# A change to a kernel

A Trainium2 kernel in raw Bass. Each change is traced through the code before it is run; then its result is given, and at the end why.

## The inputs

From the reference program:

~~~python
D_MODEL = 1024
BATCH = 1
SEQ = 2048
DEPTH = 1
CHUNK = 64
NORM_EPS = 1e-6
L2_EPS = 1e-6
CONV_WIDTH = D_MODEL // 2
CONV_K = 3
HGRN_HEADS = 4
HGRN_DK = 128
HGRN_DV = 128
HGRN_WIDTH = HGRN_HEADS * HGRN_DK
GDN_QK_HEADS = 4
GDN_V_HEADS = 8
GDN_DK = 128
GDN_DV = 128
GDN_CONV_K = 4
GDN_QK_WIDTH = GDN_QK_HEADS * GDN_DK
GDN_V_WIDTH = GDN_V_HEADS * GDN_DV
N_BRANCHES = 3
IN_SPLITS = (CONV_WIDTH, CONV_WIDTH, CONV_WIDTH, CONV_WIDTH,
             HGRN_WIDTH, HGRN_WIDTH, HGRN_HEADS * HGRN_DV, HGRN_HEADS * HGRN_DV,
             GDN_QK_WIDTH, GDN_QK_WIDTH, GDN_V_WIDTH, GDN_V_HEADS, GDN_V_HEADS, GDN_V_WIDTH,
             N_BRANCHES * D_MODEL)
IN_COLS = sum(IN_SPLITS)
MIN_F = 1e-30
kernel_name = "hybrid_conv_hgrn2_gdn_gated_merge"
_drawn_inputs = setup_inputs
def setup_inputs(seed: int = 0) -> dict:
    key = jax.random.key(seed)
    ks = jax.random.split(key, 16)
    f32 = jnp.float32
    nrm = lambda k, shape, scale: jax.random.normal(k, shape, f32) * scale
    dt = jnp.exp(jax.random.uniform(ks[7], (DEPTH, GDN_V_HEADS), f32, np.log(1e-3), np.log(1e-1)))
    return {
        "x": nrm(ks[0], (BATCH, SEQ, D_MODEL), 1.0),
        "norm_w": 1.0 + nrm(ks[1], (DEPTH, D_MODEL), 0.02),
        "w_in": nrm(ks[2], (DEPTH, D_MODEL, IN_COLS), D_MODEL ** -0.5),
        "b_gate": nrm(ks[3], (DEPTH, N_BRANCHES * D_MODEL), 0.1),
        "conv_a": nrm(ks[4], (DEPTH, CONV_K, CONV_WIDTH), CONV_K ** -0.5),
        "conv_c": nrm(ks[5], (DEPTH, GDN_CONV_K, 2 * GDN_QK_WIDTH + GDN_V_WIDTH), GDN_CONV_K ** -0.5),
        "a_log": jnp.log(jax.random.uniform(ks[6], (DEPTH, GDN_V_HEADS), f32, 1.0, 16.0)),
        "dt_bias": dt + jnp.log(-jnp.expm1(-dt)),
        "lower_bounds": nrm(ks[8], (DEPTH, HGRN_WIDTH), 0.5),
        "hgrn_norm_w": 1.0 + nrm(ks[9], (DEPTH, HGRN_DV), 0.02),
        "gdn_norm_w": 1.0 + nrm(ks[10], (DEPTH, GDN_DV), 0.02),
        "w_out_a": nrm(ks[11], (DEPTH, CONV_WIDTH, D_MODEL), CONV_WIDTH ** -0.5),
        "w_out_b": nrm(ks[12], (DEPTH, HGRN_HEADS * HGRN_DV, D_MODEL), (HGRN_HEADS * HGRN_DV) ** -0.5),
        "w_out_c": nrm(ks[13], (DEPTH, GDN_V_WIDTH, D_MODEL), GDN_V_WIDTH ** -0.5),
        "w_o": nrm(ks[14], (DEPTH, D_MODEL, D_MODEL), D_MODEL ** -0.5),
        "final_norm_w": 1.0 + nrm(ks[15], (D_MODEL,), 0.02),
    }
def setup_inputs(seed=0):
    import zlib
    import numpy as np
    out = dict(_drawn_inputs(seed))
    spreads = {}
    factors = {'norm_w': 3.089,
     'b_gate': 3.016,
     'hgrn_norm_w': 8.0,
     'gdn_norm_w': 8.0,
     'final_norm_w': 2.861}
    for name, (base, spread) in spreads.items():
        noise = np.random.default_rng([zlib.crc32(name.encode()), seed]).standard_normal(out[name].shape)
        drawn = base * np.exp(spread * noise) if base else spread * noise
        out[name] = __import__('jax').numpy.asarray(drawn.astype(out[name].dtype))
    for name, factor in factors.items():
        out[name] = (out[name] * factor).astype(out[name].dtype)
    return out
~~~

## The kernel

This version passes the check below. Parts that the changes do not touch are left out, as marked.

~~~python
from contextlib import ExitStack
import concourse.bass as bass
from concourse import mybir
F32 = mybir.dt.float32
F32R = mybir.dt.float32r
I32 = mybir.dt.int32
ALU = mybir.AluOpType
ACT = mybir.ActivationFunctionType
P = 128
LEVELS = P.bit_length() - 1
BLK = 512
EPS = 1e-6
MIN_F = 1e-30
F_SPLIT = 2.0 ** -60
NEG_HALF = -0.5
# ... lines 16 to 22 left out
        self.kt = self.d // P
# ... lines 24 to 27 left out
        self.win = self.seq // P
        self.blk = self.seq // BLK
        widths = [self.wa] * 4 + [self.hh] * 4 + [self.qh, self.qh, self.vh]
        at = [0]
# ... lines 32 to 38 left out
class Ahead:
    def __init__(self, sem, per, turns=1):
        self.sem, self.per, self.turns = sem, per, turns
    def credit(self, engine):
        engine.sem_inc(self.sem, self.per * self.turns)
    def at(self, turn, k):
        return turn * self.per + (self.per * self.turns + k)
def wait_apart(engine, sem, value, passed):
    engine.wait_ge(sem, value)
    engine.sem_inc(passed, 1)
def free_ap(ap, offset, dims):
    return bass.AP(ap.tensor, ap.offset + offset, [list(ap.ap[0])] + [list(x) for x in dims])
def across(ap, n):
    return free_ap(ap, 0, [[0, n], [1, ap.shape[-1]]])
def spread(ap, n):
    return free_ap(ap, 0, [[ap.ap[-1][0], ap.shape[-1]], [0, n]])
def vector_rows(dm):
    rows, at = {}, 0
# ... lines 57 to 107 left out
def constants(nc, dm, io, keep):
    rows = vector_rows(dm)
    n = rows["end"]
    with ExitStack() as c:
        vec = c.enter_context(nc.sbuf_tensor("vec", [P, P], F32))
        low = c.enter_context(nc.sbuf_tensor("low", [P, 4, dm.hh], F32))
        ps = c.enter_context(nc.psum_tensor("ps_vec", [P, P], F32))
        S = {k: c.enter_context(nc.semaphore("c_" + k)) for k in "loaded made turned copied low_exp low gave".split()}
        ident, ones, cols, eps = keep["ident"], keep["ones"], keep["cols"], keep["eps"]
# ... lines 117 to 122 left out
        with nc.Block() as block:
            @block.sync
            def _(sp):
                for name, src in sources:
                    sp.dma_start(vec[rows[name]:rows[name] + src.shape[0], :], src).then_inc(S["loaded"], 16)
                for name, dst in (("a_log", keep["a_log"]), ("dt_bias", keep["dt_bias"])):
                    src = io[name]
                    sp.dma_start(dst[:], bass.AP(src.tensor, 0, [[0, P], [1, dm.vh]])).then_inc(S["loaded"], 16)
                sp.wait_ge(S["loaded"], 16 * (len(sources) + 2))
            @block.gpsimd
            def _(pool):
                pool.memset(ident[:], 0.0).then_inc(S["made"], 1)
                pool.memset(ones[:], 1.0).then_inc(S["made"], 1)
                pool.memset(eps[:], EPS).then_inc(S["made"], 1)
                pool.wait_ge(S["made"], 3)
                pool.affine_select(out=ident[:], in_=ident[:], compare_op=ALU.not_equal, fill=1.0, base=0,
                                   pattern=[[-1, P]], channel_multiplier=1).then_inc(S["made"], 1)
            @block.tensor
            def _(pe):
                pe.wait_ge(S["made"], 4)
                pe.wait_ge(S["loaded"], 16 * (len(sources) + 2))
                nc.tensor.transpose(ps[:, 0:n], vec[0:n, :], ident[0:n, 0:n]).then_inc(S["turned"], 1)
            @block.scalar
            def _(act):
                nc.scalar.preload_act_table_set(TABLES)
                act.wait_ge(S["low"], 1)
                nc.scalar.activation(low[:, 1, :], low[:, 0, :], ACT.Exp).then_inc(S["low_exp"], 1)
            @block.vector
            def _(dve):
                dve.wait_ge(S["turned"], 1)
                nc.vector.tensor_copy(cols[:, 0:n], ps[:, 0:n]).then_inc(S["copied"], 1)
                dve.wait_ge(S["copied"], 1)
                lw = cols[:, rows["lower"]:rows["lower"] + dm.hh]
                nc.vector.tensor_tensor(low[:, 0, :], lw, lw, ALU.subtract).then_inc(S["low"], 1)
                dve.wait_ge(S["low_exp"], 1)
                nc.vector.reciprocal(low[:, 2, :], low[:, 1, :]).then_inc(S["low"], 1)
                dve.wait_ge(S["low"], 2)
                nc.vector.tensor_tensor(low[:, 3, :], low[:, 1, :], low[:, 2, :], ALU.mult).then_inc(S["low"], 1)
                dve.wait_ge(S["low"], 3)
                nc.vector.tensor_tensor(keep["lb"][:], low[:, 3, :], low[:, 3, :], ALU.subtract).then_inc(S["low"], 1)
                dve.wait_ge(S["low"], 4)
                nc.vector.tensor_scalar(keep["one_less_lb"][:], keep["lb"][:], -1.0, 1.0, ALU.mult, ALU.add).then_inc(S["low"], 1)
# ... lines 165 to 310 stand in the diff
    for name, k in (("hk", dm.hh), ("hq", dm.hh), ("h_neg_g", dm.hh), ("hv", dm.hh), ("hz", dm.hh),
                    ("q", dm.qh), ("k", dm.qh), ("v", dm.vh), ("z", dm.vh)):
        at[name] = n
# ... lines 314 to 316 left out
def pass_on(engine, sem, value, *others):
    engine.wait_ge(sem, value)
# ... lines 319 to 325 stand in the diff
    SB, HK = dm.seq // (2 * BLK), K // 2
    pairs = []
    for sb in range(SB):
# ... lines 329 to 340 left out
    N = len(pairs)
    assert N % SB == 0
    last_of = [sb * (N // SB) + N // SB - 1 for sb in range(SB)]
# ... lines 344 to 349 left out
        for of, j in ((p, P1), (q, P4), (p, P2), (q, P3), (p, P6), (p, P5), (p, P7)):
# ... lines 351 to 356 left out
        for of, j in ((p + 1, P1), (p, P4), (p + 1, P2), (p, P3), (p + 1, P6), (p + 1, P5), (p + 1, P7)):
# ... lines 358 to 379 left out
    x_by_dve = [p for p in range(N) if kind[p] in ("taps", "gated")]
# ... lines 381 to 390 stand in the diff
        ring = sb_("ring", [P, RING, BLK])
        fresh = sb_("fresh", [P, BLK])
        tails = sb_("tails", [P, dm.wa + 2 * dm.qh + dm.vh, 3])
        bank = lambda n: c.enter_context(nc.psum_tensor(n, [P, BLK], F32))
        X, Y, Z = ([bank(f"p_{n}{i}") for i in range(2)] for n in "xyz")
        own_sems = []
        def sem(n):
            own_sems.append(nc.alloc_semaphore("p_" + n))
            return own_sems[-1]
        w_in, b_in = [sem(f"w_in{i}") for i in range(2)], [sem(f"b_in{i}") for i in range(4)]
        high, low, prod = sem("high"), sem("low"), sem("prod")
# ... lines 402 to 405 left out
        b_high, b_low_pool, b_low_dve, b_sum = sem("b_high"), sem("b_low_pool"), sem("b_low_dve"), sem("b_sum")
        by_act, by_dve, conved, posted = sem("by_act"), sem("by_dve"), sem("conved"), sem("posted")
# ... lines 408 to 414 stand in the diff
        t_place = {P5: craw[:, 0, :, :], P6: craw[:, 1, :, :], P4: ring[:], P7: work[:]}
        def t_sum(j):
            if j in (P5, P6):
                return free_ap(t_place[j], 0, [[BLK, HK], [1, BLK]])
            return t_place[j]
        b_raw = {P1: 0, P2: 1, P3: 2, "b12": 3}
        b12 = bl[:, P4, :, :].bitcast(F32)
        b_order = (P1, P5, P2, P3, P6, P4, P7)
        pool_lows, dve_lows = (P1, P5, P2, P3), (P6, P7, P4)
# ... lines 424 to 429 left out
        def wait_c_free(engine, p, u, t):
# ... lines 431 to 435 left out
            else:
                engine.wait_ge(posted, posted_of.index(p - 2) + 1)
        def x_free(engine, p):
            if p in x_by_act:
                engine.wait_ge(x_act, x_by_act.index(p) + 1)
            else:
                engine.wait_ge(x_dve, x_by_dve.index(p) + 1)
        with nc.Block() as block:
            @block.sync
            def _(sp):
                def load_weights(p):
                    if p >= 2:
# ... lines 448 to 454 stand in the diff
                        sp.wait_ge(prod, product_no[last_of[sb - 1], P3])
                    src = lambda k, t: h_dram[HK * k:HK * k + HK, :, (2 * sb + t) * BLK:(2 * sb + t + 1) * BLK].rearrange("k p n -> p k n")
                    for j, k, t in ((P1, 0, 0), ("b12", 0, 1), (P2, 1, 0), (P3, 1, 1)):
                        to = b12 if j == "b12" else bl[:, j, :, :].bitcast(F32)
                        sp.dma_start(to, src(k, t)).then_inc(b_in[b_raw[j]], 16)
                def store(x):
                    p, part, t = x
                    sb, g, _, _, to, _ = pairs[p]
# ... lines 463 to 469 left out
                    elif kind[p] == "gate":
                        dst = g_dram[to[part], :, cut]
                    elif kind[p] == "forget":
                        dst = s_dram[{"v": to[1], "k": tiles["hk"] + g, "n": tiles["h_neg_g"] + g}[part], :, cut]
# ... lines 474 to 481 stand in the diff
                    own = [x for x in results if x[0] == q]
                    first = 2 if q is not None and kind[q] == "forget" else 0
                    for x in own[:first]:
                        store(x)
# ... lines 486 to 498 left out
            def _(pool):
# ... lines 500 to 502 left out
                pool.memset(free_ap(fresh[:], 0, [[P, BLK // P], [1, 1]]), 0.0).then_inc(zeroed, 1)
                def low_part(p, j):
                    pool.wait_ge(high, form_no[p, j])
# ... lines 506 to 518 stand in the diff
                            low_part(of, j)
                    if p in last_of and p + 1 < N:
                        token_lows(pairs[p][0] + 1)
                fill_masks(pool, keep["masks"], masks_set, masks_cut)
            @block.tensor
# ... lines 524 to 535 stand in the diff
                                                 stop=(k == HK - 1 and a == 2), skip_group_check=not opens)
# ... lines 537 to 566 left out
            def _(act):
                fn = nc.scalar.activation
                def high_part(p, j):
# ... lines 570 to 585 stand in the diff
                    wait_slot(act, x)
                    if kind[x[0]] == "silu":
                        fn(slot(x), src, ACT.Silu).then_inc(by_act, 1)
                    else:
                        at = rows["b_gate"] + pairs[x[0]][1] + x[1]
                        fn(slot(x), src, ACT.Sigmoid, bias=keep["cols"][:, at:at + 1]).then_inc(by_act, 1)
# ... lines 592 to 594 left out
                def from_x(q):
                    act.wait_ge(prod, product_no[q, P4])
# ... lines 597 to 650 left out
                def finish_last(q):
                    if kind[q] == "conv":
                        silu_conv((q, 0, 1))
                    elif kind[q] == "forget":
                        logs_of(q, 1)
                        nc.scalar.preload_act_table_set(SILU_TABLES)
# ... lines 657 to 663 stand in the diff
                    if p > 0:
                        act.wait_ge(c11, p)
                    fn(m1[:], X[p % 2][:], ACT.Copy).then_inc(m1_ready, 1)
# ... lines 667 to 707 left out
            def _(dve):
                tt, ts, stt = nc.vector.tensor_tensor, nc.vector.tensor_scalar, nc.vector.scalar_tensor_tensor
                chain = [0]
                def link(ins):
                    chain[0] += 1
                    ins.then_inc(step, 1)
# ... lines 714 to 744 stand in the diff
                    dve.wait_ge(s_made, 4 * p + 1)
                    tt(half(p, 1, 0), half(p, 0, 0), half(p, 1, 0), ALU.subtract).then_inc(s_made, 1)
                    dve.wait_ge(s_made, 4 * p + 2)
                def second_sum(p):
                    dve.wait_ge(low, form_no[p, P1])
                    tt(half(p, 0, 0), s1[:], half(p, 0, 0), ALU.subtract).then_inc(s_made, 1)
                def fourth_sum(p):
                    dve.wait_ge(low, form_no[p, P2])
                    dve.wait_ge(s_made, 4 * p + 3)
                    tt(half(p, 0, 1), half(p, 0, 1), half(p, 0, 0), ALU.subtract).then_inc(s_made, 1)
                def take_c11(p):
                    dve.wait_ge(prod, product_no[p, P2])
# ... lines 757 to 880 left out
                dve.wait_ge(zeroed, 3)
# ... lines 882 to 888 stand in the diff
                        finish_last(before(q))
# ... lines 890 to 918 left out
def recur(nc, dm, keep, s_dram, y_dram):
    tiles, H, Q, V = branch_tiles(dm), dm.hh, dm.qh, dm.vh
# ... lines 921 to 925 left out
    win = dm.win
# ... lines 927 to 931 left out
    with ExitStack() as c:
        sb = lambda n, s, d=F32: c.enter_context(nc.sbuf_tensor(n, s, d))
# ... lines 934 to 937 left out
        col, neg_b = sb("col", [P, 3, win, V]), sb("neg_b", [P, win, V])
# ... lines 939 to 945 left out
        R, TT, W = sb("R", [P, V, P]), sb("T", [P, V, P]), sb("W", [P, V, P])
        vt, kt = sb("vt", [P, V, P]), sb("kt", [P, Q, P])
# ... lines 948 to 956 left out
        sems, per = {}, {}
# ... lines 958 to 969 left out
        k_in, ak_out, x_in, x_out, xt_out, r_in, t_in = (c.enter_context(nc.semaphore("r_" + n)) for n in (
# ... lines 971 to 973 left out
        zeroed, zero_out, split, m_col, col_exp, cols, pairs_set = (c.enter_context(nc.semaphore("r_" + n)) for n in (
# ... lines 975 to 980 left out
        ab = keep["ab"][:, 0:win * 2 * V].rearrange("p (w c) -> p w c", c=2 * V)
# ... lines 982 to 996 left out
                def load(w):
                    if w >= 2:
                        wait(sp, w - 2, "t1h_ready", 1)
                        wait(sp, w - 2, "t1c_ready", 2)
                    sp.dma_start(zin[:, w % 2, :, :], s_dram[of_c + NK:of_c + NK + NZ, :, cut(w)].rearrange("t p n -> p t n")).then_inc(z_in[w % 2], 16)
                    sp.dma_start(hin[:, w % 2, :, :], s_dram[0:NH, :, cut(w)].rearrange("t p n -> p t n")).then_inc(h_in[w % 2], 16)
                def store(w):
                    u = w % 2
                    wait(sp, w, "y_h", 1)
                    sp.dma_start(y_dram[dm.wa:dm.wa + H, :, cut(w)].rearrange("t p n -> p t n"), yh[:, u, :, :]).then_inc(yh_out[u], 16)
                    wait(sp, w, "y_c", 2)
                    sp.dma_start(y_dram[dm.wa + H:dm.wa + H + V, :, cut(w)].rearrange("t p n -> p t n"), yc[:, u, :, :]).then_inc(yc_out[u], 16)
# ... lines 1009 to 1139 left out
                mm, turn, ident = nc.tensor.matmul, nc.tensor.transpose, keep["ident"][:]
# ... lines 1141 to 1503 left out
                def over(mask, l, n):
                    return free_ap(mask[:, l, :], 0, [[0, n], [1, P]]).bitcast(I32)
# ... lines 1506 to 1694 left out
def merge(nc, dm, io, keep, y_dram, g_dram, out):
    D, T, R = dm.d // P, dm.blk, BLK // P
    NY = dm.wa + dm.hh + dm.vh
    assert dm.wa == dm.hh == 4 and dm.vh == 8 and dm.kt == D == 8 and dm.d == 2 * BLK
    UNITS, SLOTS = 4 * D * T, 3
    with ExitStack() as c:
        sb = lambda n, s, d=F32: c.enter_context(nc.sbuf_tensor("m_" + n, s, d))
# ... lines 1702 to 1711 left out
        Q = [c.enter_context(nc.psum_tensor(f"b_o{i}", [P, 2, BLK], F32)) for i in range(4)]
        sem = lambda n: c.enter_context(nc.semaphore("m_" + n))
        w_in, g_in = [sem(f"w_in{s}") for s in range(SLOTS)], [sem(f"g_in{b}") for b in range(3)]
        y_in, o_in = [sem(f"y_in{k}") for k in range(4)], sem("o_in")
        x_in, x_out, fw_in = [sem(f"x_in{s}") for s in range(2)], [sem(f"x_out{s}") for s in range(2)], sem("fw_in")
        w_high, w_low, y_high, y_low, o_high, o_low = (sem(n) for n in ("w_high", "w_low", "y_high", "y_low", "o_high", "o_low"))
        unit_done, row_done = sem("unit_done"), sem("row_done")
        gated, summed, m_high, m_low = sem("gated"), sem("summed"), sem("m_high"), sem("m_low")
        added, stat, out_ready = sem("added"), sem("stat"), sem("out_ready")
        raw = lambda t: t.bitcast(F32)
# ... lines 1722 to 1725 left out
        with nc.Block() as block:
# ... lines 1727 to 1754 left out
                def store(r):
                    sp.wait_ge(out_ready, r + 1)
                    sp.dma_start(out[0, r * P:(r + 1) * P, :], xr[:, r % 2, :]).then_inc(x_out[r % 2], 16)
# ... lines 1758 to 1887 left out
                def statistics(r):
                    act.wait_ge(added, 2 * r + 2)
                    s = st[:, r % 2, :]
                    if r >= 2:
                        act.wait_ge(out_ready, r - 1)
                    fn(Q[of_row[r % R]][:], xr[:, r % 2, :].rearrange("p (a n) -> p a n", a=2), ACT.Square, accum_out=s[:, 0:1]).then_inc(stat, 1)
                    act.wait_ge(stat, 3 * r + 1)
                    fn(s[:, 1:2], s[:, 0:1], ACT.Ln, scale=1.0 / dm.d, bias=keep["eps"][:, 0:1]).then_inc(stat, 1)
                    act.wait_ge(stat, 3 * r + 2)
                    fn(s[:, 2:3], s[:, 1:2], ACT.Exp, scale=NEG_HALF).then_inc(stat, 1)
# ... lines 1898 to 1915 left out
            def _(dve):
# ... lines 1917 to 1939 left out
                def add_row(r):
                    dve.wait_ge(x_in[r % 2], 16 * (r // 2) + 16)
                    for b in range(2):
                        half = xr[:, r % 2, b * BLK:(b + 1) * BLK]
# ... lines 1944 to 1959 left out
def hybrid_trunk(nc, io, out):
    dm = Dims(io["x"], io["w_in"], io["w_out_a"], io["w_out_b"], io["w_out_c"])
    h_dram = nc.dram_tensor("h_scratch", [dm.kt, P, dm.seq], F32).ap()
    s_dram = nc.dram_tensor("branch_scratch", [branch_tiles(dm)["end"], P, dm.seq], F32).ap()
    y_dram = nc.dram_tensor("y_scratch", [dm.wa + dm.hh + dm.vh, P, dm.seq], F32).ap()
    g_dram = nc.dram_tensor("gate_scratch", [3 * dm.kt, P, dm.seq], F32).ap()
    with ExitStack() as c:
        sb = lambda n, s, d=F32: c.enter_context(nc.sbuf_tensor(n, s, d))
        keep = {"ident": sb("ident", [P, P]), "ones": sb("ones", [P, P]), "cols": sb("cols", [P, P]),
                "eps": sb("eps", [P, 1]), "a_log": sb("a_log_t", [P, dm.vh]), "dt_bias": sb("dt_bias_t", [P, dm.vh]),
                "lb": sb("lb", [P, dm.hh]), "one_less_lb": sb("one_less_lb", [P, dm.hh]), "head_w": sb("head_w", [P, 2]),
# ... lines 1971 to 1978 stand in the diff
        "hgrn_norm_w", "gdn_norm_w", "w_out_a", "w_out_b", "w_out_c", "w_o", "final_norm_w"]
def kernel(**inputs):
# ... lines 1981 to 1985 left out
    arrays, io = {}, {}
    for name in _INS:
        a = _np.ascontiguousarray(inputs[name])
        arrays[f"in_{name}_dram"] = a
        io[name] = nc.dram_tensor(f"in_{name}_dram", a.shape, _mybir.dt.from_np(a.dtype), kind="ExternalInput").ap()
# ... lines 1991 to 1994 left out
~~~

## The check

Each version is built for the chip and then run in the instruction-level simulator with its race detector on. The run must end, and the outputs must be finite and agree with the reference within bounds. A version can fail by a data race, a semaphore race, a deadlock, NaN or inf, wrong values, a read of memory that it has not written, or a refusal by the build. The simulator fills memory that was never written with NaN and refuses most reads of bytes that still belong to an earlier tile. The race detector takes semaphore waits and drains, with what follows from them, as order. Queue order serves between TensorE's matmuls and transposes, except in the row-tile case below; on another engine it does not order a compute instruction's write after an earlier compute instruction's read, whatever the distance. It also counts as data races, when nothing orders them, two engines on one PSUM bank and 32-partition quadrant, reads included; two matmuls from different row tiles of one tiling mode into one bank and quadrant; and two Pool instructions in which different Q7 cores both read or both write the same 16 partitions, the cores being counted from each operand's start partition. A wait on an engine's compute instruction covers its earlier compute instructions. Most reads of SBUF or PSUM bytes last written under another tensor's name are refused, padding included.

## Change 1, to the kernel above

~~~diff
--- before.py
+++ after.py
@@ -165,146 +165,215 @@
                 for k, name in enumerate(("hgrn_w", "gdn_w")):
                     nc.vector.tensor_scalar(keep["head_w"][:, k:k + 1], cols[:, rows[name]:rows[name] + 1], float(P) ** -0.5,
                                             None, ALU.mult).then_inc(S["low"], 1)
-def norm_and_transpose(nc, dm, io, keep, h_dram):
+def norm_and_transpose(nc, dm, io, keep, h_dram, front):
     rows = vector_rows(dm)
     K, V = dm.kt, dm.vh
+    HK, T = K // 2, dm.win
+    first = 2 * BLK // P
+    per = BLK // P
+    XIN, XN, SETS = 3, 2, 3
+    bh, bl = front["h_high"], front["h_low"]
+    assert T == 2 * first
     with ExitStack() as c:
         sb = lambda n, s, d=F32: c.enter_context(nc.sbuf_tensor(n, s, d))
-        xin, xn = sb("xin", [P, 2, dm.d]), sb("xn", [P, 2, dm.d])
-        ht = sb("ht", [P, 2, K, P])
+        xin, xn = sb("xin", [P, XIN, dm.d]), sb("xn", [P, XN, dm.d])
+        hraw = sb("hraw", [P, 4, HK, BLK])
+        ht = sb("ht", [P, per, K, P])
         wsm = sb("wsm", [P, K, 2 * V])
-        stat = sb("stat", [P, 2, 3])
-        z = sb("z", [P, 6, dm.win * V])
-        ps = [c.enter_context(nc.psum_tensor(f"ps_h{i}", [P, BLK], F32)) for i in range(6)]
+        stat = sb("stat", [P, T, 3])
+        small = sb("small", [2 * V, 2, BLK])
+        z = sb("z", [P, 6, T * V])
+        ps = [c.enter_context(nc.psum_tensor(f"ps_h{i}", [P, BLK], F32)) for i in range(2 * SETS)]
+        ps_s = [c.enter_context(nc.psum_tensor(f"ps_s{i}", [P, BLK], F32)) for i in range(2)]
         sem = lambda n: c.enter_context(nc.semaphore("n_" + n))
-        x_in = [Ahead(sem(f"x_in{u}"), 16) for u in range(2)]
-        h_out = [Ahead(sem(f"h_out{u}"), 16) for u in range(2)]
-        squared, rstd, scaled, turned = Ahead(sem("squared"), 1), Ahead(sem("rstd"), 2), Ahead(sem("scaled"), 1), Ahead(sem("turned"), 1, 2)
-        weighted, small, kept = Ahead(sem("weighted"), 2, 2), Ahead(sem("small"), 1, 2), Ahead(sem("kept"), 1, 2)
-        w_in, passed = sem("w_in"), sem("passed")
-        tail_v, tail_a = sem("tail_v"), sem("tail_a")
-        turns = dm.win // 2
+        x_in = [sem(f"x_in{i}") for i in range(XIN)]
+        h_out = [sem(f"h_out{i}") for i in range(per)]
+        squared, rstd, scaled, turned, weighed = sem("squared"), sem("rstd"), sem("scaled"), sem("turned"), sem("weighed")
+        summed, kept, columns, tabbed, w_in = sem("summed"), sem("kept"), sem("columns"), sem("tabbed"), sem("w_in")
+        b_high, b_low_pool, b_low_dve, b_sum = sem("b_high"), sem("b_low_pool"), sem("b_low_dve"), sem("b_sum")
+        tail_v, tail_a, w0_in = sem("tail_v"), sem("tail_a"), sem("w0_in")
         nw = keep["cols"][:, rows["norm_w"]:rows["norm_w"] + K]
         hd = h_dram.rearrange("k p n -> p k n")
+        B11, B12, B21, B22 = range(4)
+        raw_of = {P1: B11, P2: B21, P3: B22, P5: B11, P7: B12, P6: B22, P4: B21}
+        highs = (P1, P2, P3, P5, P7, P6, P4)
+        pool_lows, dve_lows = (P1, P2, P5), (P3, P7, P6, P4)
+        sums = {P5: 1, P7: 2, P6: 3, P4: 4}
         with nc.Block() as block:
             @block.sync
             def _(sp):
+                def load(t):
+                    if t >= XIN:
+                        sp.wait_ge(scaled, t - XIN + 1)
+                    sp.dma_start(xin[:, t % XIN, :], io["x"][0, t * P:(t + 1) * P, :]).then_inc(x_in[t % XIN], 16)
+                def store(t):
+                    sp.wait_ge(weighed, 2 * t + 2)
+                    sp.dma_start(hd[:, :, t * P:(t + 1) * P], ht[:, t % per, :, :]).then_inc(h_out[t % per], 16)
+                load(0)
                 sp.dma_start(wsm[:], io["w_in"][0, :, dm.c_beta:dm.c_beta + 2 * V].rearrange("(k p) c -> p k c", p=P)).then_inc(w_in, 16)
-                for u in range(2):
-                    h_out[u].credit(sp)
-                def load_pair(i):
-                    for u in range(2):
-                        wait_apart(sp, scaled.sem, i * 2 + (u + 1), passed)
-                        sp.dma_start(xin[:, u, :], io["x"][0, bass.ds((i * 2 + u) * P, P), :]).then_inc(x_in[u].sem, 16)
-                def store_pair(i):
-                    for u in range(2):
-                        w = i * 2 + u
-                        wait_apart(sp, weighted.sem, weighted.at(w, 2), passed)
-                        sp.dma_start(hd[:, :, bass.ds(w * P, P)], ht[:, u, :, :]).then_inc(h_out[u].sem, 16)
-                load_pair(0)
-                with sp.Fori(0, turns - 1) as i:
-                    load_pair(i + 1)
-                    store_pair(i)
-                store_pair(turns - 1)
-                for u in range(2):
-                    sp.wait_ge(h_out[u].sem, 16 * turns + 16)
-                sp.wait_ge(w_in, 16)
+                for t in range(1, T):
+                    load(t)
+                    if t - 3 >= first:
+                        store(t - 3)
+                for t in range(T - 3, T):
+                    store(t)
+                for u, col in enumerate(front["first"]):
+                    sp.dma_start(front["raw0"][:, u, :, :], io["w_in"][0, :, col:col + P].rearrange("(k p) c -> p k c", p=P)).then_inc(w0_in, 16)
+                for i in range(per):
+                    sp.wait_ge(h_out[i], 16 * ((T - first) // per))
+                sp.wait_ge(w0_in, 32)
+            @block.gpsimd
+            def _(pool):
+                for n, j in enumerate(pool_lows):
+                    pool.wait_ge(b_high, highs.index(j) + 1)
+                    nc.gpsimd.tensor_tensor(bl[:, j, :, :], hraw[:, raw_of[j], :, :], bh[:, j, :, :].bitcast(F32), ALU.subtract).then_inc(b_low_pool, 1)
             @block.scalar
             def _(act):
+                fn = nc.scalar.activation
+                def statistics(t):
+                    act.wait_ge(x_in[t % XIN], 16 * (t // XIN) + 16)
+                    if t >= XN:
+                        act.wait_ge(turned, t - XN + 1)
+                    s = stat[:, t, :]
+                    fn(xn[:, t % XN, :], xin[:, t % XIN, :], ACT.Square, accum_out=s[:, 0:1]).then_inc(squared, 1)
+                    act.wait_ge(squared, t + 1)
+                    fn(s[:, 1:2], s[:, 0:1], ACT.Ln, scale=1.0 / dm.d, bias=keep["eps"][:, 0:1]).then_inc(rstd, 1)
+                    act.wait_ge(rstd, 2 * t + 1)
+                    fn(s[:, 2:3], s[:, 1:2], ACT.Exp, scale=NEG_HALF).then_inc(rstd, 1)
+                def high(j):
+                    if j in sums:
+                        act.wait_ge(b_sum, sums[j])
+                    else:
+                        act.wait_ge(weighed, 2 * (per if j in (P1, P2) else first))
+                    fn(bh[:, j, :, :], hraw[:, raw_of[j], :, :], ACT.Copy).then_inc(b_high, 1)
+                def keep_small(g):
+                    act.wait_ge(summed, g + 1)
+                    if g >= 2:
+                        act.wait_ge(columns, g - 1)
+                    fn(small[:, g % 2, :], ps_s[g % 2][0:2 * V, :], ACT.Copy).then_inc(kept, 1)
                 nc.scalar.preload_act_table_set(TABLES)
-                for t in (squared, rstd):
-                    t.credit(act)
-                def statistics(i, u):
-                    w = i * 2 + u
-                    act.wait_ge(x_in[u].sem, i * 16 + 16)
-                    act.wait_ge(scaled.sem, w + 1)
-                    act.wait_ge(turned.sem, turned.at(w, -1))
-                    nc.scalar.activation(xn[:, u, :], xin[:, u, :], ACT.Square, accum_out=stat[:, u, 0:1]).then_inc(squared.sem, 1)
-                    act.wait_ge(squared.sem, squared.at(w, 1))
-                    nc.scalar.activation(stat[:, u, 1:2], stat[:, u, 0:1], ACT.Ln, scale=1.0 / dm.d, bias=keep["eps"][:, 0:1]).then_inc(rstd.sem, 1)
-                    act.wait_ge(rstd.sem, rstd.at(w, 1))
-                    nc.scalar.activation(stat[:, u, 2:3], stat[:, u, 1:2], ACT.Exp, scale=NEG_HALF).then_inc(rstd.sem, 1)
-                for u in range(2):
-                    statistics(0, u)
-                with act.Fori(0, turns - 1) as i:
-                    for u in range(2):
-                        statistics(i + 1, u)
+                after = {4: [lambda: high(P1)], 5: [lambda: high(P2)], 6: [lambda: keep_small(0)], 9: [lambda: high(P3)],
+                         10: [lambda: high(P5), lambda: keep_small(1)], 11: [lambda: high(P7)], 13: [lambda: high(P6)],
+                         14: [lambda: high(P4), lambda: keep_small(2)]}
+                for t in range(T):
+                    statistics(t)
+                    for step in after.get(t, ()):
+                        step()
+                keep_small(3)
                 act.wait_ge(tail_v, 3)
-                nc.scalar.activation(z[:, 1, :], z[:, 0, :], ACT.Exp, scale=-1.0).then_inc(tail_a, 1)
-                nc.scalar.activation(z[:, 4, :], z[:, 3, :], ACT.Exp).then_inc(tail_a, 1)
-                nc.scalar.activation(keep["a_log"][:], keep["a_log"][:], ACT.Exp).then_inc(tail_a, 1)
+                fn(z[:, 1, :], z[:, 0, :], ACT.Exp, scale=-1.0).then_inc(tail_a, 1)
+                fn(z[:, 4, :], z[:, 3, :], ACT.Exp).then_inc(tail_a, 1)
+                fn(keep["a_log"][:], keep["a_log"][:], ACT.Exp).then_inc(tail_a, 1)
                 act.wait_ge(tail_a, 2)
-                nc.scalar.activation(z[:, 5, :], z[:, 4, :], ACT.Ln, bias=1.0).then_inc(tail_a, 1)
+                fn(z[:, 5, :], z[:, 4, :], ACT.Ln, bias=1.0).then_inc(tail_a, 1)
             @block.tensor
             def _(pe):
-                for t in (turned, small):
-                    t.credit(pe)
+                def turn(t):
+                    pe.wait_ge(scaled, t + 1)
+                    if t >= SETS:
+                        pe.wait_ge(weighed, 2 * (t - SETS) + 2)
+                    for k in range(K):
+                        x = nc.tensor.transpose(ps[2 * (t % SETS) + k // HK][:, (k % HK) * P:(k % HK + 1) * P], xn[:, t % XN, k * P:(k + 1) * P],
+                                                keep["ident"][:])
+                    x.then_inc(turned, 1)
+                def sums_of(g):
+                    pe.wait_ge(weighed, 2 * per * (g + 1))
+                    if g >= 2:
+                        pe.wait_ge(tabbed, g - 1)
+                    for k in range(K):
+                        h = hraw[:, 2 * (k // HK) + g, k % HK, :] if g < 2 else ht[:, :, k, :]
+                        x = nc.tensor.matmul(ps_s[g % 2][0:2 * V, :], wsm[:, k, :], h, start=(k == 0), stop=(k == K - 1))
+                    x.then_inc(summed, 1)
+                def columns_of(g):
+                    pe.wait_ge(kept, g + 1)
+                    if g >= 2:
+                        pe.wait_ge(tabbed, g - 1)
+                    for t in range(per):
+                        x = nc.tensor.transpose(ps_s[g % 2][:, 2 * V * t:2 * V * (t + 1)], small[:, g % 2, t * P:(t + 1) * P],
+                                                keep["ident"][0:2 * V, 0:2 * V])
+                    x.then_inc(columns, 1)
                 pe.wait_ge(w_in, 16)
-                with pe.Fori(0, turns) as i:
-                    for u in range(2):
-                        w = i * 2 + u
-                        pe.wait_ge(scaled.sem, w + 3)
-                        pe.wait_ge(weighted.sem, weighted.at(w, -2))
-                        for k in range(K):
-                            t = nc.tensor.transpose(ps[2 * u + k // 4][:, (k % 4) * P:(k % 4 + 1) * P], xn[:, u, k * P:(k + 1) * P], keep["ident"][:])
-                        t.then_inc(turned.sem, 1)
-                    for u in range(2):
-                        w = i * 2 + u
-                        pe.wait_ge(weighted.sem, weighted.at(w, 2))
-                        pe.wait_ge(kept.sem, kept.at(w, -1))
-                        for k in range(K):
-                            t = nc.tensor.matmul(ps[4 + u][:, 0:2 * V], ht[:, u, k, :], wsm[:, k, :], start=(k == 0), stop=(k == K - 1))
-                        t.then_inc(small.sem, 1)
+                for t in range(T):
+                    turn(t)
+                    if t >= per and t % per == 0:
+                        sums_of(t // per - 1)
+                    if t > per + 2 and t % per == 3:
+                        columns_of(t // per - 1)
+                sums_of(T // per - 1)
+                columns_of(T // per - 1)
             @block.vector
             def _(dve):
-                scaled_credit = 2
-                dve.sem_inc(scaled.sem, scaled_credit)
-                for t in (weighted, kept):
-                    t.credit(dve)
-                def normalise(w, u):
-                    dve.wait_ge(rstd.sem, rstd.at(w, 2))
-                    nc.vector.tensor_scalar(xn[:, u, :], xin[:, u, :], stat[:, u, 2:3], None, ALU.mult).then_inc(scaled.sem, 1)
-                def weigh(i, u):
-                    w = i * 2 + u
-                    dve.wait_ge(turned.sem, turned.at(w, 1))
-                    dve.wait_ge(h_out[u].sem, i * 16 + 16)
-                    dve.wait_ge(small.sem, small.at(w, -1))
+                tt, ts = nc.vector.tensor_tensor, nc.vector.tensor_scalar
+                def normalise(t):
+                    dve.wait_ge(rstd, 2 * t + 2)
+                    ts(xn[:, t % XN, :], xin[:, t % XIN, :], stat[:, t, 2:3], None, ALU.mult).then_inc(scaled, 1)
+                def weigh(t):
+                    dve.wait_ge(turned, t + 1)
+                    if t >= first + per:
+                        dve.wait_ge(h_out[t % per], 16 * ((t - first) // per))
+                        dve.wait_ge(summed, t // per)
                     for b in range(2):
-                        nc.vector.tensor_tensor(ht[:, u, 4 * b:4 * b + 4, :], ps[2 * u + b][:].rearrange("p (k n) -> p k n", n=P),
-                                                spread(nw[:, 4 * b:4 * b + 4], P), ALU.mult).then_inc(weighted.sem, 1)
-                def keep_small(w, u):
-                    dve.wait_ge(small.sem, small.at(w, 1))
-                    nc.vector.tensor_copy(keep["ab"][:, bass.ds(w * (2 * V), 2 * V)], ps[4 + u][:, 0:2 * V]).then_inc(kept.sem, 1)
-                for u in range(2):
-                    normalise(u, u)
-                with dve.Fori(0, turns - 1) as i:
-                    for u in range(2):
-                        weigh(i, u)
-                        normalise(i * 2 + (u + 2), u)
-                    for u in range(2):
-                        keep_small(i * 2 + u, u)
-                for u in range(2):
-                    weigh(turns - 1, u)
-                for u in range(2):
-                    keep_small(dm.win - 2 + u, u)
-                dve.wait_ge(kept.sem, kept.at(dm.win, 0))
-                ab = keep["ab"][:, 0:dm.win * 2 * V].rearrange("p (w c) -> p w c", c=2 * V)
+                        if t < first:
+                            to = hraw[:, 2 * b + t // per, :, (t % per) * P:(t % per + 1) * P]
+                        else:
+                            to = ht[:, t % per, HK * b:HK * b + HK, :]
+                        tt(to, ps[2 * (t % SETS) + b][:].rearrange("p (k n) -> p k n", n=P), spread(nw[:, HK * b:HK * b + HK], P),
+                           ALU.mult).then_inc(weighed, 1)
+                def block_sum(j):
+                    if j == P5:
+                        dve.wait_ge(weighed, 2 * first)
+                        dve.wait_ge(summed, 2)
+                        dve.wait_ge(b_low_pool, pool_lows.index(P1) + 1)
+                    elif j == P6:
+                        dve.wait_ge(b_low_dve, dve_lows.index(P3) + 1)
+                        dve.wait_ge(b_sum, sums[P7])
+                    elif j == P4:
+                        dve.wait_ge(b_low_pool, pool_lows.index(P2) + 1)
+                        dve.wait_ge(b_sum, sums[P6])
+                    else:
+                        dve.wait_ge(b_sum, sums[P5])
+                    of = lambda b: hraw[:, b, :, :]
+                    to, a, b = {P5: (B11, B12, B11), P7: (B12, B22, B12), P6: (B22, B22, B11), P4: (B21, B21, B22)}[j]
+                    if j == P6:
+                        dve.wait_ge(b_sum, sums[P5])
+                    tt(of(to), of(a), of(b), ALU.subtract).then_inc(b_sum, 1)
+                def low(j):
+                    dve.wait_ge(b_high, highs.index(j) + 1)
+                    if j in sums:
+                        dve.wait_ge(b_sum, sums[j])
+                    tt(bl[:, j, :, :], hraw[:, raw_of[j], :, :], bh[:, j, :, :].bitcast(F32), ALU.subtract).then_inc(b_low_dve, 1)
+                def table(g):
+                    dve.wait_ge(columns, g + 1)
+                    n = 2 * V * per
+                    nc.vector.tensor_copy(keep["ab"][:, g * n:(g + 1) * n], ps_s[g % 2][:, 0:n]).then_inc(tabbed, 1)
+                after = {8: [lambda: block_sum(P5)], 9: [lambda: block_sum(P7), lambda: low(P3)], 10: [lambda: block_sum(P6)],
+                         11: [lambda: low(P7)], 12: [lambda: block_sum(P4), lambda: table(0), lambda: table(1)], 13: [lambda: low(P6)], 14: [lambda: low(P4)], 15: [lambda: table(2)]}
+                for t in range(2):
+                    normalise(t)
+                for t in range(T):
+                    weigh(t)
+                    if t + 2 < T:
+                        normalise(t + 2)
+                    for step in after.get(t, ()):
+                        step()
+                table(T // per - 1)
+                dve.wait_ge(tabbed, T // per)
+                ab = keep["ab"][:, 0:T * 2 * V].rearrange("p (w c) -> p w c", c=2 * V)
                 zz = lambda k: z[:, k, :].rearrange("p (w c) -> p w c", c=V)
-                over = lambda t: free_ap(t[:], 0, [[0, dm.win], [1, V]])
+                over = lambda t: free_ap(t[:], 0, [[0, T], [1, V]])
                 nc.vector.tensor_copy(zz(0), ab[:, :, 0:V]).then_inc(tail_v, 1)
-                nc.vector.tensor_tensor(zz(2), ab[:, :, V:2 * V], over(keep["dt_bias"]), ALU.add).then_inc(tail_v, 1)
+                tt(zz(2), ab[:, :, V:2 * V], over(keep["dt_bias"]), ALU.add).then_inc(tail_v, 1)
                 dve.wait_ge(tail_v, 2)
                 nc.vector.scalar_tensor_tensor(z[:, 3, :], z[:, 2, :], -1.0, z[:, 2, :], ALU.mult, ALU.min).then_inc(tail_v, 1)
                 dve.wait_ge(tail_a, 4)
                 dve.wait_ge(tail_v, 3)
                 nc.vector.scalar_tensor_tensor(z[:, 2, :], z[:, 2, :], 0.0, z[:, 5, :], ALU.max, ALU.add).then_inc(tail_v, 1)
-                nc.vector.tensor_scalar(z[:, 1, :], z[:, 1, :], 1.0, None, ALU.add).then_inc(tail_v, 1)
-                nc.vector.tensor_scalar(keep["a_log"][:], keep["a_log"][:], -1.0, None, ALU.mult).then_inc(tail_v, 1)
+                ts(z[:, 1, :], z[:, 1, :], 1.0, None, ALU.add).then_inc(tail_v, 1)
+                ts(keep["a_log"][:], keep["a_log"][:], -1.0, None, ALU.mult).then_inc(tail_v, 1)
                 dve.wait_ge(tail_v, 6)
-                nc.vector.memset(keep["ab"][:, dm.win * 2 * V:], 0.0).then_inc(tail_v, 1)
                 nc.vector.reciprocal(z[:, 0, :], z[:, 1, :]).then_inc(tail_v, 1)
-                nc.vector.tensor_tensor(ab[:, :, 0:V], zz(2), over(keep["a_log"]), ALU.mult).then_inc(tail_v, 1)
-                dve.wait_ge(tail_v, 9)
+                tt(ab[:, :, 0:V], zz(2), over(keep["a_log"]), ALU.mult).then_inc(tail_v, 1)
+                dve.wait_ge(tail_v, 8)
                 nc.vector.tensor_copy(ab[:, :, V:2 * V], zz(0)).then_inc(tail_v, 1)
 def branch_tiles(dm):
     at, n = {}, 0
@@ -319,7 +388,7 @@
     for other in others:
         engine.sem_inc(other, 1)
 P1, P2, P3, P4, P5, P6, P7 = range(7)
-def project(nc, dm, io, keep, h_dram, s_dram, y_dram, g_dram):
+def project(nc, dm, io, keep, front, h_dram, s_dram, y_dram, g_dram):
     rows, tiles, K = vector_rows(dm), branch_tiles(dm), dm.kt
     groups = dm.wa
     assert dm.wa == dm.hh == dm.qh and dm.seq % (2 * BLK) == 0 and K % 2 == 0
@@ -381,10 +450,10 @@
     posted_of = [p for p in range(N) if kind[p] not in ("silu", "gate")]
     with ExitStack() as c:
         sb_ = lambda n, s, d=F32: c.enter_context(nc.sbuf_tensor(n, s, d))
-        raw = sb_("w_raw", [P, 2, 2, K, P])
+        raw = [front["raw0"], sb_("w_raw", [P, 2, K, P])]
         s1 = sb_("w_s1", [P, HK, P])
         wh, wl = sb_("w_high", [P, 7, HK, P], F32R), sb_("w_low", [P, 7, HK, P], F32R)
-        bh, bl = sb_("h_high", [P, 7, HK, BLK], F32R), sb_("h_low", [P, 7, HK, BLK], F32R)
+        bh, bl = front["h_high"], front["h_low"]
         m1, u2, u3 = sb_("m1", [P, BLK]), sb_("u2", [P, 2, BLK]), sb_("u3", [P, BLK])
         craw = sb_("c_raw", [P, 2, 2, 3 + 2 * BLK])
         work = sb_("work", [P, 4, BLK])
@@ -408,7 +477,7 @@
         exped, ranged, logged, z_silu = sem("exped"), sem("ranged"), sem("logged"), sem("z_silu")
         out_done = [sem(f"out_done{r}") for r in range(RING)]
         zeroed, step, masks_set, masks_cut = sem("zeroed"), sem("step"), sem("masks_set"), sem("masks_cut")
-        half = lambda p, u, k: raw[:, p % 2, u, HK * k:HK * k + HK, :]
+        half = lambda p, u, k: raw[p % 2][:, u, HK * k:HK * k + HK, :]
         place = lambda p, j: {P1: half(p, 0, 0), P2: half(p, 0, 1), P4: half(p, 1, 1), P5: s1[:], P6: half(p, 0, 0),
                               P7: half(p, 1, 0), P3: half(p, 0, 1)}[j]
         of_unit = lambda p, u, t: craw[:, p % 2, u, 3 + t * BLK:3 + (t + 1) * BLK]
@@ -448,7 +517,7 @@
                         sp.wait_ge(low, form_no[p - 2, P3])
                     for u in range(2):
                         col = pairs[p][3][u]
-                        sp.dma_start(raw[:, p % 2, u, :, :], io["w_in"][0, :, col:col + P].rearrange("(k p) c -> p k c", p=P)
+                        sp.dma_start(raw[p % 2][:, u, :, :], io["w_in"][0, :, col:col + P].rearrange("(k p) c -> p k c", p=P)
                                      ).then_inc(w_in[p % 2], 16)
                 def load_tokens(sb):
                     if sb > 0:
@@ -474,8 +543,6 @@
                     else:
                         dst = s_dram[to[part], :, cut]
                     sp.dma_start(dst, slot(x)).then_inc(out_done[ring_no[x] % RING], 16)
-                load_weights(0)
-                load_tokens(0)
                 load_weights(1)
                 for p in range(N):
                     q = before(p)
@@ -506,13 +573,12 @@
                     nc.gpsimd.tensor_tensor(wl[:, j, :, :], place(p, j), wh[:, j, :, :].bitcast(F32), ALU.subtract).then_inc(low, 1)
                 def token_lows(sb):
                     for j in pool_lows:
-                        pool.wait_ge(b_high, 7 * sb + b_order.index(j) + 1)
+                        pool.wait_ge(b_high, 7 * (sb - 1) + b_order.index(j) + 1)
                         src = t_sum(P5) if j == P5 else bl[:, j, :, :].bitcast(F32)
-                        pool.wait_ge(b_sum, 4 * sb + {P1: 1, P2: 3, P5: 1, P3: 4}[j])
+                        pool.wait_ge(b_sum, 4 * (sb - 1) + {P1: 1, P2: 3, P5: 1, P3: 4}[j])
                         nc.gpsimd.tensor_tensor(bl[:, j, :, :], src, bh[:, j, :, :].bitcast(F32), ALU.subtract).then_inc(b_low_pool, 1)
                 for j in (P1, P2, P6, P5, P7):
                     low_part(0, j)
-                token_lows(0)
                 for p in range(N):
                     for of, j in ((p + 1, P1), (p, P4), (p + 1, P2), (p, P3), (p + 1, P6), (p + 1, P5), (p + 1, P7)):
                         if of < N:
@@ -524,12 +590,12 @@
             def _(pe):
                 def product(p, j, to, opens):
                     pe.wait_ge(low, form_no[p, j])
-                    if p == 0 or p - 1 in last_of:
+                    if p - 1 in last_of:
                         sb = pairs[p][0]
                         if j in pool_lows:
-                            pe.wait_ge(b_low_pool, len(pool_lows) * sb + pool_lows.index(j) + 1)
+                            pe.wait_ge(b_low_pool, len(pool_lows) * (sb - 1) + pool_lows.index(j) + 1)
                         else:
-                            pe.wait_ge(b_low_dve, len(dve_lows) * sb + dve_lows.index(j) + 1)
+                            pe.wait_ge(b_low_dve, len(dve_lows) * (sb - 1) + dve_lows.index(j) + 1)
                     for k in range(HK):
                         for a, (w, h) in enumerate(((wh, bh), (wl, bh), (wh, bl))):
                             x = nc.tensor.matmul(to[:], w[:, j, k, :], h[:, j, k, :], start=(opens and k == 0 and a == 0),
@@ -570,16 +636,16 @@
                     if p > 0:
                         act.wait_ge(prod, product_no[p - 1, j])
                     if j in (P1, P2, P4):
-                        act.wait_ge(w_in[p % 2], 32 * (p // 2) + 32)
+                        act.wait_ge(w_in[p % 2], 32 * (p // 2) + 32 * (p % 2))
                     else:
                         act.wait_ge(s_made, 4 * p + {P5: 1, P7: 2, P6: 3, P3: 4}[j])
                     fn(wh[:, j, :, :], place(p, j), ACT.Copy).then_inc(high, 1)
                 def token_highs(sb):
                     for j in b_order:
                         if j in b_raw:
-                            act.wait_ge(b_in[b_raw[j]], 16 * sb + 16)
+                            act.wait_ge(b_in[b_raw[j]], 16 * sb)
                         else:
-                            act.wait_ge(b_sum, 4 * sb + {P5: 1, P6: 2, P4: 3, P7: 4}[j])
+                            act.wait_ge(b_sum, 4 * (sb - 1) + {P5: 1, P6: 2, P4: 3, P7: 4}[j])
                         src = bl[:, j, :, :].bitcast(F32) if j in b_raw else t_sum(j)
                         fn(bh[:, j, :, :], src, ACT.Copy).then_inc(b_high, 1)
                 def squash(x, src):
@@ -657,7 +723,6 @@
                 nc.scalar.preload_act_table_set(SILU_TABLES)
                 for j in (P1, P2, P6, P5, P7):
                     high_part(0, j)
-                token_highs(0)
                 for p in range(N):
                     q, more = before(p), p + 1 < N
                     act.wait_ge(prod, product_no[p, P1])
@@ -714,31 +779,31 @@
                     dve.wait_ge(step, chain[0])
                 def token_sums(sb):
                     for j in (P1, "b12"):
-                        dve.wait_ge(b_in[b_raw[j]], 16 * sb + 16)
+                        dve.wait_ge(b_in[b_raw[j]], 16 * sb)
                     if sb > 0:
                         for r in range(RING):
                             upto = [n for n in range(len(results)) if n % RING == r and results[n][0] <= last_of[sb - 1]]
                             dve.wait_ge(out_done[r], 16 * len(upto))
                     b11, b21, b22 = (bl[:, j, :, :].bitcast(F32) for j in (P1, P2, P3))
                     tt(t_sum(P5), b12, b11, ALU.subtract).then_inc(b_sum, 1)
-                    dve.wait_ge(b_sum, 4 * sb + 1)
-                    dve.wait_ge(b_in[b_raw[P3]], 16 * sb + 16)
+                    dve.wait_ge(b_sum, 4 * (sb - 1) + 1)
+                    dve.wait_ge(b_in[b_raw[P3]], 16 * sb)
                     tt(t_sum(P6), b22, t_sum(P5), ALU.subtract).then_inc(b_sum, 1)
-                    dve.wait_ge(b_sum, 4 * sb + 2)
-                    dve.wait_ge(b_in[b_raw[P2]], 16 * sb + 16)
+                    dve.wait_ge(b_sum, 4 * (sb - 1) + 2)
+                    dve.wait_ge(b_in[b_raw[P2]], 16 * sb)
                     tt(t_sum(P4), b21, t_sum(P6), ALU.subtract).then_inc(b_sum, 1)
                     tt(t_sum(P7), b22, b12, ALU.subtract).then_inc(b_sum, 1)
                     for j in dve_lows:
-                        dve.wait_ge(b_high, 7 * sb + b_order.index(j) + 1)
-                        dve.wait_ge(b_sum, 4 * sb + 4)
+                        dve.wait_ge(b_high, 7 * (sb - 1) + b_order.index(j) + 1)
+                        dve.wait_ge(b_sum, 4 * (sb - 1) + 4)
                         tt(bl[:, j, :, :], t_sum(j), bh[:, j, :, :].bitcast(F32), ALU.subtract).then_inc(b_low_dve, 1)
-                    dve.wait_ge(b_low_pool, len(pool_lows) * sb + len(pool_lows))
-                    dve.wait_ge(b_low_dve, len(dve_lows) * sb + len(dve_lows))
+                    dve.wait_ge(b_low_pool, len(pool_lows) * (sb - 1) + len(pool_lows))
+                    dve.wait_ge(b_low_dve, len(dve_lows) * (sb - 1) + len(dve_lows))
                     nc.vector.memset(craw[:, :, :, 0:3], 0.0).then_inc(step, 1)
                     chain[0] += 1
                     dve.wait_ge(step, chain[0])
                 def early_sums(p):
-                    dve.wait_ge(w_in[p % 2], 32 * (p // 2) + 32)
+                    dve.wait_ge(w_in[p % 2], 32 * (p // 2) + 32 * (p % 2))
                     if p > 0:
                         dve.wait_ge(low, form_no[p - 1, P5])
                     tt(s1[:], half(p, 1, 0), half(p, 1, 1), ALU.add).then_inc(s_made, 1)
@@ -882,7 +947,6 @@
                 early_sums(0)
                 second_sum(0)
                 fourth_sum(0)
-                token_sums(0)
                 for p in range(N):
                     q, more = before(p), p + 1 < N
                     if q is not None and before(q) is not None:
@@ -1971,8 +2035,12 @@
                 "ab": sb("ab", [P, (dm.win + 1) * 2 * dm.vh]),
                 "masks": {"causal": sb("causal", [P, P]), "later": sb("later", [P, P])}}
         constants(nc, dm, io, keep)
-        norm_and_transpose(nc, dm, io, keep, h_dram)
-        project(nc, dm, io, keep, h_dram, s_dram, y_dram, g_dram)
+        with ExitStack() as f:
+            fb = lambda n, s, d: f.enter_context(nc.sbuf_tensor(n, s, d))
+            front = {"h_high": fb("h_high", [P, 7, dm.kt // 2, BLK], F32R), "h_low": fb("h_low", [P, 7, dm.kt // 2, BLK], F32R),
+                     "raw0": fb("w_raw0", [P, 2, dm.kt, P], F32), "first": (dm.c_q, dm.c_k)}
+            norm_and_transpose(nc, dm, io, keep, h_dram, front)
+            project(nc, dm, io, keep, front, h_dram, s_dram, y_dram, g_dram)
         recur(nc, dm, keep, s_dram, y_dram)
         merge(nc, dm, io, keep, y_dram, g_dram, out)
 _INS = ["x", "norm_w", "w_in", "b_gate", "conv_a", "conv_c", "a_log", "dt_bias", "lower_bounds",
~~~

### Trace

1. The hunks in order.
- `constants` tail: context only.
- `norm_and_transpose`: `Fori` loops become unrolled loops over T = dm.win = 16 windows, with K = 8, HK = 4, V = 8, first = 8, per = 4. New buffers are `xin` (3 slots), `xn` (2), `hraw`, `ht` (4 slots), `small`, a larger `stat`, six `ps` banks and two `ps_s` banks. New semaphores are `weighed`, `summed`, `columns`, `tabbed`, the `b_*` set and `w0_in`. It now fills `h_high`, `h_low` and `raw0`, and drops the memset of the tail of `ab`.
- `project`: takes `front`. `raw` becomes a two-entry list. The prologue for sb 0 and pair 0 is dropped, and the waits on `w_in`, `b_in`, `b_high`, `b_sum`, `b_low_pool` and `b_low_dve` are rebased.
- `hybrid_trunk`: allocates `front` around both phases.

2. Space. `front` takes 57344 + 57344 + 8192 = 122880 bytes per partition. The norm phase takes xin 12288, xn 8192, hraw 32768, ht 16384, wsm 512, stat 192, small 4096 and z 3072, which is 77504. `keep` adds about 3.8 KB. The total is near 204100 against about 208 KiB = 212992, roughly 8.8 KB free. PSUM is 6 + 2 = 8 banks of 2 KiB, exactly the eight available. `project` holds the same bytes as before, since 16384 for `w_raw` is now 8192 + 8192. Space closes.

3. Front of the pipeline. `load(t)` waits `scaled >= t-2`, so slot t%3 was last read by `normalise(t-3)`. `statistics(t)` writes `xn[t%2]` after `turned >= t-1`, which is the transposes of t-2. `turn(t)` reuses bank pair t%3 after `weighed >= 2(t-3)+2`, both halves of `weigh(t-3)`. No unordered access is left there.

4. Does `hraw` get the right blocks? `weigh(t)` for t < 8 writes index 2b + t//4: 0 = B11, 1 = B12, 2 = B21, 3 = B22. The sums give P5 = B12-B11 in B11, P7 = B22-B12 in B12, P6 = B22-P5 in B22 and P4 = B21-P6 in B21. These are the formulas of `token_sums`.

5. Are those in-place sums ordered after the old readers? P5 waits `weighed >= 16`, `summed >= 2` and `b_low_pool >= 1`. Pool's low of P1 itself waited `b_high >= 1`, so ScalarE, Pool and TensorE are done with B11. P6 waits `b_low_dve >= 1`, which follows `b_high >= 3`, and `b_sum >= 2`. P4 waits `b_low_pool >= 2` and `b_sum >= 3`. P7 waits `b_sum >= 1`. Issue order on ScalarE (P1, P2, P3, P5, P7, P6, P4) matches `highs`; on VectorE the lows run P3, P7, P6, P4 as in `dve_lows`. This closes.

6. Can the interleaving progress through the early windows?
- ScalarE after t = 4: `high(P1)` waits `weighed >= 8`, which is `weigh(3)`. VectorE reaches it after `normalise(4)`, whose statistics are already done.
- TensorE at t = 4: `turn(4)`, then `sums_of(0)` on `weighed >= 8`, giving summed = 1.
- ScalarE after t = 6: `keep_small(0)` waits `summed >= 1`, giving kept = 1.
- TensorE at t = 7: `columns_of(0)` waits `kept >= 1`, giving columns = 1.
- TensorE at t = 8: `sums_of(1)` waits `weighed >= 16`, giving summed = 2. The g >= 2 branch is not taken.
- VectorE after `weigh(8)`, `normalise(10)`: `block_sum(P5)` waits `summed >= 2`, which is met.
- ScalarE after t = 10: `high(P5)` on `b_sum >= 1`, and `keep_small(1)` on `summed >= 2`. Both are met.
- TensorE at t = 11: `columns_of(1)` waits `kept >= 2`, giving columns = 2.
- VectorE finishes `weigh(11)`, `normalise(13)` and `low(P7)`, so weighed = 24.

7. Window 12 on VectorE. `weigh(12)` starts with `turned >= 13`, which `turn(12)` supplies: it needs scaled 13 and weighed 20, both present. Since 12 >= first + per = 12, it then runs `dve.wait_ge(h_out[t % per], 16 * ((t - first) // per))`, that is `h_out[0] >= 16`. `store(8)` supplies this after weighed 18. Next comes `dve.wait_ge(summed, t // per)`, that is `summed >= 3`.

8. Who raises `summed` to 3? The only increment is at the end of `sums_of(g)`, once per g, and it stands at 2 after g = 1. The third comes from `sums_of(2)`, issued by TensorE at t = 12 after `turn(12)`. It waits `weighed >= 2*4*3 = 24`, which is met. Then, as g = 2, it runs `pe.wait_ge(tabbed, g - 1)`, that is `tabbed >= 1`.

9. Who raises `tabbed` to 1? Only `table(g)` does, on VectorE. Its first call is in `after[12]`: `12: [lambda: block_sum(P4), lambda: table(0), lambda: table(1)]`. The loop is `weigh(t)`, then `normalise(t + 2)`, then the steps of `after[t]`. So `table(0)` stands behind `weigh(12)` in VectorE's own stream, and `weigh(12)` cannot issue its first product before `summed >= 3`.

10. Is there any escape? `tabbed` has no credit and no other increment, and `summed` has none outside TensorE. The condition `t >= first + per` is true at 12 and the condition `g >= 2` is true at 2. Entries 8 to 11 of `after` hold no `table`. The cycle is VectorE `weigh(12)` → `summed` 3 → TensorE `sums_of(2)` → `tabbed` 1 → VectorE `table(0)` → behind `weigh(12)`. It holds on every schedule. Each wait is individually reasonable: one guards `ht[0]` against the matmul of windows 8 to 11, the other guards `ps_s[0]`.

11. Does anything fail earlier? `ps_s[0]` passes from TensorE to ScalarE through `summed`, and back to TensorE through `kept`. `columns_of` uses a 16-row operand, but its write follows `kept`, so row tiles do not overlap in the bank. The operands are legal: Pool touches only SBUF, and PSUM writes are fp32. No earlier fault shows.

12. The remaining hunks. In `project`, `w_in` for even p becomes 32*(p//2), because pair 0 comes from `raw0`, waited as `w0_in >= 32`. `b_in` for sb 1 is 16, matching one load. The b counts drop by one superblock. `h_dram` is stored only for windows 8 to 15, the half that sb = 1 reads. Whether `(dm.c_q, dm.c_k)` equals `pairs[0][3]` rests on lines left out. None of this is reached.

13. Weighing. The rebasing and the sums hold on the printed lines, but the first phase should stop at window 12 with VectorE waiting on `summed` and TensorE on `tabbed`. The fault is certain and is met before any output. The forecast is a deadlock.

Verdict before the run: it deadlocks (chance of passing: 2 in 100).

### Result

The version deadlocked.

~~~text
DeadlockException: Deadlock detected!
simulate(): machine quiescent with 41 timeline(s) still parked — deadlock:
  core 0 I-155: parked on SemWait { wait: SyncWait { sync_type: semaphore, id: 118, ant_name: Some("n_weighed"), wait_mode: sem_ge_imm, wait_value: Some(26), wait_reg: None }, receive_overhead_ns: 0 }
  core 0 I-300: parked on SemWait { wait: SyncWait { sync_type: semaphore, id: 127, ant_name: Some("n_b_sum"), wait_mode: sem_ge_imm, wait_value: Some(4), wait_reg: None }, receive_overhead_ns: 8 }
  core 0 I-480: parked on SemWait { wait: SyncWait { sync_type: semaphore, id: 122, ant_name: Some("n_tabbed"), wait_mode: sem_ge_imm, wait_value: Some(1), wait_reg: None }, receive_overhead_ns: 29 }
  core 0 I-624: parked on SemWait { wait: SyncWait { sync_type: semaphore, id: 119, ant_name: Some("n_summed"), wait_mode: sem_ge_imm, wait_value: Some(3), wait_reg: None }, receive_overhead_ns: 7 }
[cut]
~~~

## Trying a fix

Steps 8 to 10 found it: `n_summed` 3 is `weigh(12)`, `n_tabbed` 1 is `sums_of(2)`; `n_weighed` 26 and `n_b_sum` 4 trail behind. `table(0)` must precede `weigh(12)`. Window 11 suits it: `columns_of(0)` precedes `turn(8)`, and both guards remain.

~~~diff
--- before.py
+++ after.py
@@ -348,5 +348,5 @@
                     nc.vector.tensor_copy(keep["ab"][:, g * n:(g + 1) * n], ps_s[g % 2][:, 0:n]).then_inc(tabbed, 1)
                 after = {8: [lambda: block_sum(P5)], 9: [lambda: block_sum(P7), lambda: low(P3)], 10: [lambda: block_sum(P6)],
-                         11: [lambda: low(P7)], 12: [lambda: block_sum(P4), lambda: table(0), lambda: table(1)], 13: [lambda: low(P6)], 14: [lambda: low(P4)], 15: [lambda: table(2)]}
+                         11: [lambda: low(P7), lambda: table(0)], 12: [lambda: block_sum(P4), lambda: table(1)], 13: [lambda: low(P6)], 14: [lambda: low(P4)], 15: [lambda: table(2)]}
                 for t in range(2):
                     normalise(t)
~~~

`table(0)` now raises `tabbed` to 1 ahead of `weigh(12)`, so `sums_of(2)` can raise `summed` to 3. `table(1)` still precedes `sums_of(3)`, and `table(2)` follows `columns_of(2)`; no count or buffer changes. The remaining risk lies in `project`, which the deadlock hid: without `token_sums(0)`, the first zeroing of `craw[:, :, :, 0:3]` and the match of `first` with `pairs[0][3]` rest on left-out lines. A pass is likely. Chance of passing: 80 in 100.

The patched version passed the check.

The run confirms that the cycle is gone and shows no fault behind it, the doubts about `craw` and `first` included; the patched version was not run on a chip. The patch cures the fault: both guards stay, and `table(0)` only moves from `after[12]` to `after[11]`. No part of the change is given up. Entries 8 to 10 of `after` would serve too, since `columns_of(0)` precedes `turn(8)`.

## Why change 1 failed

The rule comes from the code: a wait must not depend on an increment placed behind it in its own stream, even through another engine. Before the change, `keep_small` emptied each window's sums in the trip that weighed the window (VectorE's last trip is written out after its `Fori`), and `kept` carried a credit of two turns, so TensorE asked only for copies that VectorE had issued in an earlier trip. A chip would hang too: the Trainium skill's page on debugging hangs lists unsatisfiable semaphore waits as a cause; not run.

The trace in hindsight. The forecast of the trace was right, and steps 7 to 10 decided it. Step 12 left the match of `(dm.c_q, dm.c_k)` with `pairs[0][3]` to lines left out; the patched version, which keeps that code, passes, and so settles it for the simulator, along with the fit in memory of step 2 and the block sums of steps 4 and 5.

To carry over. When a loop is unrolled into hand-placed steps per engine, take each wait at every trip where its condition is true, beginning with the first, and check that the increment it needs does not stand later in the waiting engine's own stream, directly or through another engine's wait.
